# A change to a kernel

A Trainium2 kernel in raw Bass. Each change is traced through the code before it is run; then its result is given, and at the end why.

## The inputs

From the reference program:

~~~python
D_MODEL = 1024
BATCH = 1
SEQ = 256
DEPTH = 2
CHUNK = 64
Q_BLOCK = 128
MEM_LEN = 256
A_HEADS = 8
A_HEAD_DIM = 64
A_LEFT_CHUNKS = 8
A_BAND = (A_LEFT_CHUNKS + 1) * CHUNK
A_REL_MIN = -(CHUNK - 1)
A_REL_MAX = 256
A_REL_SIZE = A_REL_MAX - A_REL_MIN + 1
B_HEADS = 8
B_Q_LORA = 384
B_KV_LORA = 256
B_NOPE = 64
B_ROPE = 32
B_V = 64
ROPE_BASE = 10000.0
C_HEADS = 8
C_HEAD_DIM = 64
N_BRANCHES = 3
BRANCH_WIDTH = 512
A_COLS = 3 * A_HEADS * A_HEAD_DIM
B_COLS = B_Q_LORA + B_KV_LORA + B_ROPE
C_COLS = 3 * C_HEADS * C_HEAD_DIM
GATE_COLS = N_BRANCHES * D_MODEL
IN_COLS = A_COLS + B_COLS + C_COLS + C_HEADS + GATE_COLS
XA_HEADS = 4
XA_HEAD_DIM = 128
FFN_HIDDEN = ((8 * D_MODEL // 3 + 255) // 256) * 256
LN_EPS = 1e-5
RMS_EPS = 1e-6
CTX_LEN = 256
GRID_W = 64
A_WIDTH = 512
A_GROUPS = 4
CHUNK_2 = 128
B_QK_DIM = 64
B_V_DIM = 2 * B_QK_DIM
B_WIDTH = B_HEADS * B_V_DIM
QK_COLS = 2 * B_HEADS * B_QK_DIM
ROPE_THETA = 10000.0
C_WIDTH = 512
CONV_W = 3
N_BRANCH = 3
A_U = 0
def setup_inputs(seed=0):
    out = dict(first_inputs(seed))
    for name, value in second_inputs(seed + 1).items():
        if name != "x":
            out[name + "_2"] = value
    return out
def setup_inputs(seed=0):
    import zlib
    import numpy as np
    out = dict(_drawn_inputs(seed))
    spreads = {}
    factors = {'b_gate': 8.0,
     'b_q_norm': 8.0,
     'b_kv_norm': 8.0,
     'norm1_g_2': 4.497,
     'norm2_g_2': 18.791,
     'sgu_ln_g_2': 49.944,
     'sgu_b_2': 49.648,
     'q_norm_g_2': 29.551,
     'k_norm_g_2': 34.774,
     'lam_q1_2': 3.299,
     'lam_k1_2': 200.0,
     'lam_q2_2': 6.346,
     'lam_k2_2': 200.0,
     'subln_g_2': 200.0,
     'ffn_conv_b_2': 20.447}
    for name, (base, spread) in spreads.items():
        noise = np.random.default_rng([zlib.crc32(name.encode()), seed]).standard_normal(out[name].shape)
        drawn = base * np.exp(spread * noise) if base else spread * noise
        out[name] = __import__('jax').numpy.asarray(drawn.astype(out[name].dtype))
    for name, factor in factors.items():
        out[name] = (out[name] * factor).astype(out[name].dtype)
    return out
~~~

## The kernel

This version passes the check below. Parts that the changes do not touch are left out, as marked.

~~~python
from collections import Counter
from contextlib import ExitStack, contextmanager
import concourse.bass as bass
from concourse import mybir
F32, F32R, I32, BF16 = mybir.dt.float32, mybir.dt.float32r, mybir.dt.int32, mybir.dt.bfloat16
ALU, ACT, AX = mybir.AluOpType, mybir.ActivationFunctionType, mybir.AxisListType
P, D, T, L = 128, 1024, 256, 2
KD = D // P
CH = 512
SLOTS, UNIT = 4, 1024
FFN = 2816
NCH = FFN // 256
# ... lines 13 to 28 left out
class Count:
# ... lines 30 to 38 left out
    def next(self, sem, n=1, view=""):
        self.seen[(sem.name, view)] += n
        return self.value((sem.name, view))
    def ahead(self, sem, n=1, view=""):
        value = self.next(sem, n, view)
        self.seen[(sem.name, view)] -= n
        return value
    def skip(self, sem, n=1, view=""):
        self.seen[(sem.name, view)] += n
    @contextmanager
    def loop(self, count):
        me = (self.name, self.n)
        self.n += 1
        before = Counter(self.seen)
        with self.eng.Fori(0, count) as i:
            self.loops.append((i, self.strides.get(me, {})))
            yield i
            self.loops.pop()
        per = {k: v - before[k] for k, v in self.seen.items() if v != before[k]}
        self.found[me] = per
        for k, v in per.items():
            self.seen[k] = before[k] + v * count
def at(start, n):
    return slice(start, start + n) if isinstance(start, int) else bass.ds(start, n)
def build(nc, a, strides):
    found = {}
    with ExitStack() as ctx:
# ... lines 66 to 69 left out
        Z = sb("Z", 72 * T)
        br_hi, br_lo = sb("br_hi", 16 * T, F32R), sb("br_lo", 16 * T, F32R)
# ... lines 72 to 74 left out
        q_st, k_st = sb("q_st", 2 * T), sb("k_st", 4 * T)
        probs = sb("probs", 4 * CH)
        ytok = sb("ytok", 2 * T)
# ... lines 78 to 84 left out
        small = sb("small", 256)
# ... lines 86 to 91 left out
        aux = ctx.enter_context(nc.psum_tensor("aux", [P, 4, CH], F32))
        def sem(name):
            return ctx.enter_context(nc.semaphore(name))
        raw_free = sem("raw_free")
        hi_ready = sem("hi_ready")
        lo_ready = sem("lo_ready")
# ... lines 98 to 109 left out
        proj_ready = sem("proj_ready")
# ... lines 111 to 118 left out
        ftok_read = sem("ftok_read")
        staged = sem("staged")
        scores_done = sem("scores_done")
        maxed = sem("maxed")
        exp_done = sem("exp_done")
        trans_done = sem("trans_done")
# ... lines 125 to 132 stand in the diff
        mem_landed = sem("mem_landed")
        bias_landed = sem("bias_landed")
        glu_ready = sem("glu_ready")
        conv_out = sem("conv_out")
        hid_f32 = sem("hid_f32")
        hid_hi = sem("hid_hi")
# ... lines 139 to 182 left out
        def zt(i, n=1):
            return Z[:, i * T:(i + n) * T]
        def zdyn(i, n=1, lo=0, hi=P):
            return Z[lo:hi, at(i * T, n * T)]
        def three(ap, n):
            return ap.rearrange("p (n t) -> p n t", n=n)
# ... lines 189 to 192 left out
        def stat(step, kind, n=2):
            c = 128 + 16 * (step % 2) + dict(max=0, minus=4, total=8, ratio=12)[kind]
            return small[:, c:c + n]
# ... lines 196 to 274 left out
        def _(sp):
# ... lines 276 to 280 left out
            sp.dma_start(bforget[:, :], a["b_forget"].unsqueeze(0).to_broadcast([P, L * NH])).then_inc(bf_landed, 16)
# ... lines 282 to 308 left out
        def _(pool):
# ... lines 310 to 312 left out
            def lo_part(src):
# ... lines 314 to 316 left out
                pool.tensor_tensor(wlo[slot][:, :], raw[slot][:, :], whi[slot][:, :].bitcast(F32),
                                   ALU.subtract).then_inc(lo_ready, 1)
# ... lines 319 to 326 left out
        def _(pe):
            t = Count(pe, "pe", strides, found)
            n = [0]
            ident, ones = c1[:, 0:128], c1[:, 128:256]
# ... lines 331 to 389 left out
            def ffn():
                pe.wait_ge(inputs_ready, t.ahead(inputs_ready))
# ... lines 392 to 418 left out
            def merge(branches, base, kn, ready, n):
                with t.loop(2):
                    for br in range(branches):
                        feature_chunk(0, KD, 2)
                        if br == 0:
                            pe.wait_ge(ready, t.ahead(ready, n))
# ... lines 425 to 444 left out
            def head_fours(rows, rel=False):
                with t.loop(2) as i:
                    def scores(h):
                        if h == 0:
                            if rel:
                                pe.wait_ge(bias_landed, t.ahead(bias_landed, 32))
                            pe.wait_ge(staged, t.next(staged))
                        for tt in range(2):
                            out = aux[:, h % 2, tt * T:(tt + 1) * T]
                            if rows == 64:
                                r, q = 64 * (h % 2), h // 2 * T + tt * P
                                mm = pe.matmul(out, k_st[r:r + 64, q:q + P], k_st[r:r + 64, (2 + h // 2) * T:(3 + h // 2) * T],
                                               start=True, stop=not rel)
                            else:
                                mm = pe.matmul(out, k_st[0:rows, h * T + tt * P:h * T + (tt + 1) * P],
                                               Z[0:rows, at(i * (4 * T) + (26 + h) * T, T)], start=True, stop=True)
                            if rel:
                                mm = pe.matmul(out, c1[:, C1["flip"]:C1["flip"] + P],
                                               Z[:, at(i * (4 * T) + (50 + tt * NH + h) * T, T)], start=False, stop=True)
                        mm.then_inc(scores_done, 1)
# ... lines 465 to 467 left out
                    for h in range(4):
                        t.skip(exp_done)
                        pe.wait_ge(probs_ready, t.next(probs_ready))
                        for tt in range(2):
                            for kt in range(2):
                                c = h % 2 * CH + tt * T + kt * P
                                mm = pe.transpose(aux[:, 2, kt * T + tt * P:kt * T + (tt + 1) * P], probs[:, c:c + P], ident)
                        mm.then_inc(trans_done, 1)
                        if h < 2:
                            scores(h + 2)
                        modulation(((2,), (3,), (0,), (1,))[h])
                        pe.wait_ge(pt_ready, t.next(pt_ready))
                        r = 64 * (h % 2)
                        out = aux[r:r + 64, 3, 0:T] if h < 2 else lin[r:r + 64, 1, CH:CH + T]
                        for kt in range(2):
                            mm = pe.matmul(out, staged_v[:, kt * T + h * 64:kt * T + (h + 1) * 64],
                                           probs[:, 2 * CH + kt * T:2 * CH + (kt + 1) * T], start=(kt == 0), stop=(kt == 1))
                        mm.then_inc(pv_done, 1)
                        if h == 2:
                            modulation_trans()
# ... lines 488 to 531 stand in the diff
                token_chunk(0)
                feature_chunk(1, KD, 2)
                feature_chunk(0, KD, 4, width=160, tiles=((0, P), (32, P)))
                pe.wait_ge(sq_ready, t.next(sq_ready))
                for c0, c1_, o in ((0, 3, 0), (3, 5, T)):
                    for k in range(c0, c1_):
# ... lines 538 to 543 left out
                for k0 in range(0, KD, 4):
                    wh, wl = next_unit()
                    for k in range(k0, k0 + 4):
                        w = slice((k - k0) * NH, (k - k0 + 1) * NH)
                        for tt in range(2):
                            s = slice(k * T + tt * P, k * T + (tt + 1) * P)
# ... lines 550 to 588 left out
                for half in range(2):
                    pe.wait_ge(lin_free[1], t.next(lin_free[1]))
                    pe.wait_ge(lin_free[0], t.next(lin_free[0]))
                    for u in range(2):
                        wh, wl = next_unit()
                        for k in range(2):
                            for j in range(2):
                                c, o = k * 256 + j * P, (2 * u + j) * T
                                product(lin[:, 1, o:o + T], wh[:, c:c + P], wl[:, c:c + P],
                                        tile(br_hi, 11 + k), tile(br_lo, 11 + k), k == 0 and j == 0, k == 1)
                            vh, vl = (three(w[:, k * 256:(k + 1) * 256], 2)[:, :, 64:128] for w in (wh, wl))
                            for tt in range(2):
                                s = slice((11 + k) * T + tt * P, (11 + k) * T + (tt + 1) * P)
                                mm = token_product(lin[:, 0, tt * CH + u * P:tt * CH + (u + 1) * P],
                                                   br_hi[:, s], br_lo[:, s], vh, vl, k == 0 and u == 0, k == 1)
                        mm.then_inc(units_used, 1)
                head_fours(64, True)
                t.skip(bias_landed, 32)
                head_fours(96)
                head_fours(64)
                t.skip(lo_ready, SLOTS)
                merge(3, 0, 4, y_lo_done, 1)
                wide(KD, (in_hi, in_lo), True)
                pe.wait_ge(inputs_ready, t.next(inputs_ready))
                feature_chunk(1, KD, 2, 0, (br_hi, br_lo))
                feature_mean(aux[:, 3, 0:T], x, resid_ready, mean_ready)
# ... lines 615 to 621 stand in the diff
                feature_mean(aux[:, 2, 0:T], zt(32, 8), sq_ready, var_ready)
                ffn()
                feature_mean(lin[:, 0, 0:T], x, resid_ready, mean_ready)
                feature_mean(lin[:, 0, CH:CH + T], zt(32, 8), sq_ready, var_ready)
            def qk_squares():
                pe.wait_ge(qk_sq, t.next(qk_sq))
                for h in range(2):
                    mm = pe.matmul(aux[:, h, :], c2[:, C2["blk"]:C2["blk"] + P], probs[:, h * CH:(h + 1) * CH],
# ... lines 630 to 638 left out
            def diff_heads(kts):
                def scores(n):
                    b, r, tt = n // 4, 64 * (n // 2 % 2), n % 2
                    if n % 4 == 0:
                        pe.wait_ge(staged, t.next(staged))
                    pe.wait_ge(lin_free[tt], t.next(lin_free[tt]))
                    for m in range(2):
                        mm = pe.matmul(lin[:, tt, m * CH:m * CH + kts * P],
                                       pair_q[b][r:r + 64, m * T + tt * P:m * T + (tt + 1) * P],
                                       pair_k[b][r:r + 64, m * CH:m * CH + kts * P], start=True, stop=True)
                    mm.then_inc(scores_done, 1)
                with t.loop(2) as i:
                    scores(0)
                    scores(1)
                    for n in range(8):
                        h, tt = n // 2, n % 2
                        t.skip(exp_done)
                        pe.wait_ge(probs_ready, t.next(probs_ready))
# ... lines 657 to 659 left out
                        mm.then_inc(trans_done, 1)
                        if n < 6:
                            scores(n + 2)
                        pe.wait_ge(pt_ready, t.next(pt_ready))
# ... lines 664 to 667 left out
                        mm.then_inc(pv_done, 1)
# ... lines 669 to 728 left out
        def _(act):
            t = Count(act, "act", strides, found)
            n = [0]
            def hi_parts(count):
                for _ in range(count):
# ... lines 734 to 737 left out
                    act.activation(whi[slot][:, :], raw[slot][:, :], ACT.Copy).then_inc(hi_ready, 1)
# ... lines 739 to 747 left out
            def input_hi(dst, src):
                act.wait_ge(x_ready, t.next(x_ready))
                act.activation(dst, src, ACT.Copy).then_inc(x_hi, 1)
            def root(dst, src, done, scale, e):
                act.activation(dst, src, ACT.Sqrt, bias=eps[0:dst.shape[0], e:e + 1], scale=scale).then_inc(done, 1)
# ... lines 753 to 760 left out
            def layer_norm_rest(var):
                act.wait_ge(var_ready, t.next(var_ready))
                root(q_st[:, 0:T], var, std_ready, 1.0, 0)
                halves_hi(x)
            def head_fours():
                def exps(h):
                    act.wait_ge(maxed, t.next(maxed))
                    for tt in range(2):
                        p = probs[:, h % 2 * CH + tt * T:h % 2 * CH + (tt + 1) * T]
                        act.activation(p, p, ACT.Exp, bias=stat(h, "minus")[:, tt:tt + 1],
                                       accum_out=stat(h, "total")[:, tt:tt + 1])
                    act.drain().then_inc(exp_done, 1)
                with t.loop(2):
                    exps(0)
                    for h in range(4):
                        if h < 3:
# ... lines 777 to 794 stand in the diff
                        act.wait_ge(gate_bias, t.next(gate_bias))
                    for br in branches:
                        chunk_done(4)
                        g = base + 4 * br
                        if bias:
                            for j in range(4):
                                i = act.activation(zt(g + j), lin[:, 0, j * T:(j + 1) * T], ACT.Sigmoid,
                                                   bias=gbias[:, 4 * br + j:4 * br + j + 1])
# ... lines 803 to 806 left out
                        act.drain().then_inc(gates_ready, 1)
                        consumed(4)
            def ffn(conv):
                def hidden(p, units):
# ... lines 811 to 819 left out
                    act.activation(br_hi[:, p * CH:(p + 1) * CH], zt(12 + 2 * p, 2), ACT.Copy).then_inc(hid_hi, 1)
# ... lines 821 to 825 left out
            def first_layer(l):
# ... lines 827 to 835 left out
                act.drain()
# ... lines 837 to 845 left out
                act.drain().then_inc(f_raw, 1)
                act.wait_ge(f_abs, t.next(f_abs))
                act.activation(small[:, 64:80], small[:, 48:64], ACT.Exp, scale=-1.0)
                act.drain()
                act.activation(small[:, 80:96], small[:, 64:80], ACT.Ln, bias=eps[:, 2:3]).then_inc(f_log, 1)
# ... lines 851 to 853 left out
                act.drain().then_inc(uq_ready, 1)
                for half in range(2):
                    act.wait_ge(units_used, t.next(units_used, 2, "done"))
                    act.activation(Z[0:64, (26 + 4 * half) * T:(30 + 4 * half) * T], lin[0:64, 1, :],
                                   ACT.Copy).then_inc(lin_free[1], 1)
                    act.activation(three2(zt(34, 4))[:, :, half * T:(half + 1) * T], three2(lin[:, 0, :])[:, :, 0:T],
                                   ACT.Copy).then_inc(lin_free[0], 1)
                act.drain().then_inc(proj_ready, 1)
                for _ in range(3):
                    head_fours()
                for sl in range(SLOTS):
                    t.skip(landed[sl], 16 * ADA_UNITS // SLOTS)
# ... lines 866 to 869 left out
                act.wait_ge(mem_landed, t.next(mem_landed, 16))
                act.activation(br_hi[:, 0:8 * T], zt(20, 8), ACT.Copy).then_inc(x_hi, 1)
                consumed(8)
                evacuate(1, 4, zt(4, 4))
                layer_norm_squares()
                evacuate(0, 4, zt(28, 4))
# ... lines 876 to 882 stand in the diff
                ffn(False)
                consumed(4)
                layer_norm_squares()
                layer_norm_rest(lin[:, 0, CH:CH + T])
            def three2(ap):
                return ap.rearrange("p (n t) -> p n t", n=2)
            def rms_squares(fresh=False):
# ... lines 890 to 894 left out
                root(q_st[:, 0:T], aux[:, 3, 0:T], std_ready, 1.0, 1)
                halves_hi(zt(8, 8))
            def qk_square(c):
                act.drain()
                act.activation(probs[:, 0:2 * CH], zt(8 + 4 * c, 4), ACT.Square).then_inc(qk_sq, 1)
            def qk_root():
                act.wait_ge(qk_ss, t.next(qk_ss))
                root(k_st[:, :], aux[:, 0:2, :].rearrange("p a b -> p (a b)"), qk_std, 1.0 / 64, 1)
            def store_kv(l):
                act.drain().then_inc(v_stored, 1)
# ... lines 905 to 907 left out
            def diff_heads(kts):
                def exps(n):
                    p = n % 2
                    act.wait_ge(maxed, t.next(maxed))
                    for m in range(2):
                        i = act.activation(probs[:, (2 * p + m) * CH:(2 * p + m) * CH + kts * P],
                                           lin[:, p, m * CH:m * CH + kts * P], ACT.Exp,
                                           bias=stat(n, "minus")[:, m:m + 1], accum_out=stat(n, "total")[:, m:m + 1])
                    i.then_inc(lin_free[p], 1)
                    act.drain().then_inc(exp_done, 1)
                with t.loop(2):
                    exps(0)
                    for n in range(8):
                        if n < 7:
                            exps(n + 1)
                        act.wait_ge(trans_done, t.next(trans_done))
                        act.activation(probs_t[:, 0:kts * P], aux[:, 0, 0:kts * P], ACT.Copy).then_inc(pt_ready, 1)
            def second_layer(l, kts, rotate):
                act.dma_start(zt(60, 2), a["sgu_w"][at(l * P, P), :]).then_inc(sgu_landed, 16)
                act.dma_start(zt(62, 2), a["sgu_b"][at(l, 1), :].to_broadcast([P, CH])).then_inc(sgu_landed, 16)
                act.dma_start(zt(64), a["lam"][at(l, 1), :].to_broadcast([P, T])).then_inc(sgu_landed, 16)
                if rotate:
                    act.dma_start(zt(44, 16), a["kv_store"][at(l * P, P), :]).then_inc(kv_landed, 16)
                rms_squares()
                act.wait_ge(lam_sum, t.next(lam_sum))
                act.activation(small[:, 18:20], small[:, 16:18], ACT.Exp).then_inc(lam_exp, 1)
                evacuate(0, 4, zt(0, 4), func=ACT.Gelu_apprx_tanh)
                evacuate(1, 4, zt(4, 4), func=ACT.Gelu_apprx_tanh)
                act.drain().then_inc(gelu_ready, 1)
# ... lines 937 to 954 left out
                act.drain().then_inc(proj_ready, 1)
# ... lines 956 to 964 left out
                act.activation(small[:, 176:192], small[:, 160:176], ACT.Sqrt, scale=2.0 ** -16).then_inc(yb_std, 1)
# ... lines 966 to 968 left out
                act.activation(br_hi[:, 4 * T:12 * T], aux[:, :, :].rearrange("p a b -> p (a b)"), ACT.Copy,
                               scale=small[:, 20:21]).then_inc(yb_hi, 1)
# ... lines 971 to 983 left out
            act.dma_start(ytok[0:96, 0:T].bitcast(I32), a["positions"].to_broadcast([96, T])).then_inc(pos_landed, 16)
# ... lines 985 to 987 left out
            for table in (sinE, cosE):
                act.wait_ge(rope_ang, t.next(rope_ang))
                act.activation(table[0:96, :], probs[0:96, 0:T], ACT.Sin).then_inc(rope_sin, 1)
# ... lines 991 to 1014 left out
        def _(dve):
            t = Count(dve, "dve", strides, found)
            settle = dve.drain
            def copy(dst, src):
                return dve.tensor_scalar(dst, src, 1.0, None, ALU.mult)
            def tt_(dst, a0, b0, op):
                return dve.tensor_tensor(dst, a0, b0, op)
            def skip(units):
                t.skip(units_used, units)
            def chunk_done(units):
                dve.wait_ge(units_used, t.next(units_used, units))
            def input_lo(dst, src, hi):
                dve.wait_ge(x_hi, t.next(x_hi))
                tt_(dst, src, hi.bitcast(F32), ALU.subtract).then_inc(inputs_ready, 1)
            def split(dst, src):
                hi, lo = dst
# ... lines 1031 to 1045 left out
            def pair(hi, lo, i, k):
# ... lines 1047 to 1056 left out
            def layer_norm(g, b, mean):
                dve.wait_ge(mean_ready, t.next(mean_ready))
                for h in range(2):
                    tt_(three(x[:, half(h)], 4), three(x[:, half(h)], 4), over(mean, 4), ALU.subtract).then_inc(centred, 1)
                dve.wait_ge(std_ready, t.next(std_ready))
                dve.reciprocal(q_st[:, 0:T], q_st[:, 0:T])
                settle()
                def scale(h):
                    tt_(three(x[:, half(h)], 4), three(x[:, half(h)], 4), over(q_st[:, 0:T], 4), ALU.mult)
                def shift(h):
                    for k in range(4 * h, 4 * h + 4):
# ... lines 1068 to 1073 stand in the diff
                    def highest(h):
                        dve.wait_ge(scores_done, t.next(scores_done))
                        s = probs[:, h % 2 * CH:(h % 2 + 1) * CH]
                        mask(i, h, s, aux[:, h % 2, :])
                        settle()
# ... lines 1079 to 1092 stand in the diff
                        hi, lo = (w[:, at(i * (2 * T) + (y + b) * T, T)] for w in (br_hi, br_lo))
                        copy(hi, src)
                        settle()
                        tt_(lo, src, hi.bitcast(F32), ALU.subtract).then_inc(y_lo_done, 1)
                    def modulation_row():
                        dve.wait_ge(raw_free, t.next(raw_free, 4))
                        copy(ytok[0:2, :], lin[0:2, 0, 0:CH]).then_inc(lin_free[0], 1)
                        settle().then_inc(mod_row, 1)
                    def modulation_bias(c):
                        dve.wait_ge(mod_trans, t.next(mod_trans))
                        bias = par2_all[:, at(i * 8 + (l * NP2 + (P2["ada_b"] + part * 16 + c * 4)), 4)]
                        tt_(mods_all[:, at(i * 16 + (l * 96 + (part * 32 + c * 8)), 8)].rearrange("p (t s) -> p t s", s=2),
                            lin[:, 1, 0:8].rearrange("p (t s) -> p t s", s=2),
                            bias.unsqueeze(2).to_broadcast([P, 4, 2]), ALU.add).then_inc(lin_free[1], 1)
                    stage(i)
                    copy(three(staged_v[:, :], 2), three(zt(vbase, 4), 2)[:, :, at(i * T, T)]).then_inc(staged, 1)
                    highest(0)
                    for h in range(4):
                        if h < 3:
                            highest(h + 1)
                        divide(h)
                        if h == 2:
                            modulation_row()
                            take(0)
                    modulation_bias(0)
# ... lines 1118 to 1149 stand in the diff
                    copy(k_st[:, 2 * T:4 * T], zdyn(i * 2 + k, 2))
                return stage
# ... lines 1152 to 1161 stand in the diff
            def mask_forget(i, h, dst, src):
                bias = three(zt(50, 16), 2)[:, :, at(i * (4 * T) + h * T, T)]
                tt_(three(dst, 2), three(src, 2), bias, ALU.subtract)
            def merge(branches, base, acc, tmp, bias=False):
                with t.loop(2) as d:
                    if bias:
                        copy(gbias[:, :], par1[:, at(d * 12 + P1["b_gate"], 12)]).then_inc(gate_bias, 1)
                    out = zdyn(d * 4 + acc, 4)
                    for br in branches:
                        dve.wait_ge(gates_ready, t.next(gates_ready))
                        chunk_done(8)
                        gate = zt(base + 4 * br, 4) if bias else zt(base, 4)
                        tt_(out if br == 0 else zt(tmp, 4), lin[:, 1, :], gate, ALU.mult).then_inc(lin_free[1], 1)
                        if bias:
# ... lines 1176 to 1178 left out
                        if br:
                            tt_(out, out, zt(tmp, 4), ALU.add)
                            settle()
            def ffn(conv):
                def hidden(p, units, j):
                    if conv:
# ... lines 1185 to 1198 left out
                        for c in range(4):
                            last = dve.scalar_tensor_tensor(o[c][:, 0:T - 1], u[c][:, 1:T], w[c][:, 2:3], o[c][:, 0:T - 1],
                                                            ALU.mult, ALU.add)
                        last.then_inc(lin_free[p], 1)
# ... lines 1203 to 1209 left out
                    tt_(h, zt(8 + 2 * p, 2), value, ALU.mult).then_inc(hid_f32, 1)
# ... lines 1211 to 1215 left out
                    tt_(br_lo[:, p * CH:(p + 1) * CH], h, br_hi[:, p * CH:(p + 1) * CH].bitcast(F32),
                        ALU.subtract).then_inc(hid_lo, 1)
# ... lines 1218 to 1222 left out
            def first_layer(l):
# ... lines 1224 to 1233 left out
                copy(Z[64:96, 17 * T:18 * T], Z[96:128, 17 * T:18 * T]).then_inc(rope_in, 1)
# ... lines 1235 to 1240 left out
                tt_(av, v, nv, ALU.max).then_inc(f_abs, 1)
# ... lines 1242 to 1244 left out
                tt_(lf, small[:, 208:224], ln, ALU.subtract).then_inc(logf_ready, 1)
# ... lines 1246 to 1250 left out
                tt_(kr, probs[64:96, 0:T], probs[64:96, T:2 * T], ALU.add).then_inc(rope_done, 1)
# ... lines 1252 to 1255 left out
                copy(small[:, 112:128], aux[:, 3, 0:16]).then_inc(ftok_read, 1)
                copy(zt(12, 4), lin[:, 0, :]).then_inc(lin_free[0], 1)
                copy(zt(16, 2), lin[:, 1, 0:2 * T])
                copy(zt(70, 2), lin[:, 1, 2 * T:4 * T]).then_inc(lin_free[1], 1)
                for i in range(4):
                    q = Z[0:96, (18 + 2 * i) * T:(20 + 2 * i) * T]
                    dve.wait_ge(rope_swap, t.next(rope_swap))
                    tt_(three(probs[0:96, 0:CH], 2), three(aux[0:96, i, :], 2), over(sinE[0:96, :], 2, 96), ALU.mult)
                    tt_(three(probs[0:96, CH:2 * CH], 2), three(q, 2), over(cosE[0:96, :], 2, 96), ALU.mult)
                    settle()
                    tt_(q, probs[0:96, 0:CH], probs[0:96, CH:2 * CH], ALU.add)
# ... lines 1267 to 1269 left out
                t.skip(proj_ready)
                for tt in range(2):
                    for h in range(NH):
                        fk = zt(12 + h if h < 6 else 64 + h)
                        dve.scalar_tensor_tensor(zt(50 + tt * NH + h), fk, small[:, 112 + tt * NH + h:113 + tt * NH + h],
                                                        zt(68 + tt), ALU.subtract, ALU.subtract)
                settle()
                head_fours(stage_paired(38, 42), 46, mask_forget, 8, (l, 2))
                skip(40)
                merge((0, 1, 2), 0, 40, 36, True)
                split_halves(zt(40, 8))
# ... lines 1281 to 1288 stand in the diff
                residual(4, aux[:, :, :].rearrange("p a b -> p (a b)"))
                layer_norm(P1["ln_ffn_g"], P1["ln_ffn_b"], lin[:, 0, 0:T])
            def layer_params(l, stream):
                copy(par2[:, :], par2_all[:, at(l * NP2, NP2)])
                copy(mod[:, :], mods_all[:, :].rearrange("p (t s) -> p t s", s=2)[:, at(l * 48, 48), stream])
                settle()
# ... lines 1295 to 1298 left out
            def rms_modulate(i, shift):
                dve.wait_ge(std_ready, t.next(std_ready))
                dve.reciprocal(q_st[:, 0:T], q_st[:, 0:T])
                settle()
                def scale(h):
                    tt_(three(zt(8 + 4 * h, 4), 4), three(x[:, half(h)], 4), over(q_st[:, 0:T], 4), ALU.mult)
# ... lines 1305 to 1319 left out
            def qk_norm_chunk(c, rotate):
# ... lines 1321 to 1326 left out
                dve.scalar_tensor_tensor(z, z, par2[:, gain:gain + 1], k_st[:, :], ALU.mult, ALU.mult).then_inc(qk_norm, 1)
# ... lines 1328 to 1336 left out
            def diff_heads(kts):
                with t.loop(2) as i:
                    def stage(b):
                        for m in range(2):
                            dve.tensor_scalar(pair_q[b][:, m * T:(m + 1) * T], zdyn(i * 2 + (8 + b + 4 * m)), 64 ** -0.5, None,
                                              ALU.mult)
                            last = copy(pair_k[b][:, m * CH:m * CH + T], zdyn(i * 2 + (16 + b + 4 * m)))
                            if kts == 4:
                                if b == 0 and m == 0:
                                    dve.wait_ge(kv_landed, t.ahead(kv_landed, 16))
                                last = copy(pair_k[b][:, m * CH + T:(m + 1) * CH], zdyn(i * 2 + (44 + b + 4 * m)))
                        last.then_inc(staged, 1)
                    def highest(n):
                        dve.wait_ge(scores_done, t.next(scores_done))
                        for m in range(2):
                            dve.tensor_reduce(stat(n, "max")[:, m:m + 1], lin[:, n % 2, m * CH:m * CH + kts * P], AX.X, ALU.max)
                        settle()
                        dve.tensor_scalar(stat(n, "minus"), stat(n, "max"), -1.0, None, ALU.mult).then_inc(maxed, 1)
                    def combine(n):
                        p0, p1 = (probs[:, (2 * (n % 2) + m) * CH:(2 * (n % 2) + m) * CH + kts * P] for m in range(2))
                        ratio = stat(n, "ratio")
                        dve.wait_ge(exp_done, t.next(exp_done))
                        dve.reciprocal(ratio, stat(n, "total"))
                        settle()
                        tt_(ratio[:, 1:2], ratio[:, 1:2], small[:, 21:22], ALU.mult)
                        dve.tensor_scalar(p0, p0, ratio[:, 0:1], None, ALU.mult)
                        settle()
                        dve.scalar_tensor_tensor(p0, p1, ratio[:, 1:2], p0, ALU.mult, ALU.add).then_inc(probs_ready, 1)
                    def take(h):
                        dve.wait_ge(pv_done, t.next(pv_done, 2))
                        copy(three(zt(0, 8), 2)[:, :, at(i * (4 * P) + h * P, P)], three(aux[:, 2 + h % 2, 0:2 * P], 2))
# ... lines 1368 to 1379 stand in the diff
                layer_params(l, stream)
                rms_modulate(0, 0)
                dve.wait_ge(sgu_landed, t.next(sgu_landed, 48))
                lam0 = c2[:, at(l * 2 + NC2, 1)]
                tt_(probs[:, 0:P], zt(64)[:, 0:P], zt(64)[:, P:2 * P], ALU.mult)
                tt_(small[:, 20:21], par2[:, P2["sub_g"]:P2["sub_g"] + 1], c2[:, at(l * 2 + (NC2 + 1), 1)], ALU.mult)
                settle()
                dve.tensor_reduce(small[:, 16:18], three(probs[:, 0:P], 2), AX.X, ALU.add).then_inc(lam_sum, 1)
                dve.wait_ge(lam_exp, t.next(lam_exp))
                tt_(small[:, 22:23], small[:, 19:20], small[:, 18:19], ALU.subtract)
                settle()
                tt_(small[:, 21:22], small[:, 22:23], lam0, ALU.subtract)
                dve.wait_ge(gelu_ready, t.next(gelu_ready))
                for tt in range(2):
                    dve.bn_stats(small[:, 28 + 6 * tt:34 + 6 * tt], zt(4 + 2 * tt, 2))
                settle()
                for tt in range(2):
                    dve.bn_aggr(small[:, 40 + 2 * tt:42 + 2 * tt], small[:, 28 + 6 * tt:34 + 6 * tt])
# ... lines 1398 to 1401 left out
                for tt in range(2):
                    vt = zt(4 + 2 * tt, 2)
                    last = dve.tensor_scalar(vt, vt, small[:, 40 + 2 * tt:41 + 2 * tt], small[:, 14 + tt:15 + tt],
                                             ALU.subtract, ALU.mult)
                last.then_inc(sgu_in, 1)
# ... lines 1407 to 1419 left out
                dve.wait_ge(proj_ready, t.next(proj_ready))
# ... lines 1421 to 1458 left out
                tt_(y, y, r.unsqueeze(2).to_broadcast([P, 16, P]), ALU.mult).then_inc(yb_norm, 1)
# ... lines 1460 to 1480 left out
            dve.sem_inc(y_lo_done, 1)
# ... lines 1482 to 1614 left out
~~~

## The check

Each version is built for the chip and then run in the instruction-level simulator with its race detector on. The run must end, and the outputs must be finite and agree with the reference within bounds. A version can fail by a data race, a semaphore race, a deadlock, NaN or inf, wrong values, a read of memory that it has not written, or a refusal by the build. The simulator fills memory that was never written with NaN and refuses most reads of bytes that still belong to an earlier tile.

## Change 1, to the kernel above

~~~diff
--- before.py
+++ after.py
@@ -125,8 +125,6 @@
         pt_ready = sem("pt_ready")
         pv_done = sem("pv_done")
         probs_ready = sem("probs_ready")
-        y_tok_ready = sem("y_tok_ready")
-        y_trans_done = sem("y_trans_done")
         y_lo_done = sem("y_lo_done")
         gates_ready = sem("gates_ready")
         gate_bias = sem("gate_bias")
@@ -488,44 +486,30 @@
                     modulation((2, 3))
                     modulation_trans()
                     t.skip(y_lo_done, 2)
-            def head_pairs(pairs, rows, vbase, dv):
-                with t.loop(pairs) as pair:
-                    pe.wait_ge(y_lo_done, t.next(y_lo_done))
-                    pe.wait_ge(staged, t.next(staged))
-                    for s in range(2):
-                        for tt in range(2):
-                            mm = pe.matmul(aux[:, s, tt * T:(tt + 1) * T], q_st[0:rows, s * T + tt * P:s * T + (tt + 1) * P],
-                                           k_st[0:rows, s * 2 * T:s * 2 * T + T], start=True, stop=True)
-                        mm.then_inc(scores_done, 1)
-                    for s in range(2):
-                        if s == 1:
-                            pe.wait_ge(pt_ready, t.next(pt_ready))
-                        pe.wait_ge(exp_done, t.next(exp_done))
-                        for tt in range(2):
-                            for kt in range(2):
-                                mm = pe.transpose(aux[:, 2, kt * T + tt * P:kt * T + (tt + 1) * P],
-                                                  probs[:, s * CH + tt * T + kt * P:s * CH + tt * T + (kt + 1) * P], ident)
-                        mm.then_inc(trans_done, 1)
-                        if s == 1:
-                            values(pair, 0, vbase, dv)
+            def memory_heads():
+                def scores(h):
+                    for tt in range(2):
+                        mm = pe.matmul(aux[:, h % 2, tt * T:(tt + 1) * T], zt(h)[:, tt * P:(tt + 1) * P], zt(4 + h),
+                                       start=True, stop=True)
+                    mm.then_inc(scores_done, 1)
+                pe.wait_ge(staged, t.next(staged))
+                scores(0)
+                scores(1)
+                for h in range(4):
+                    t.skip(exp_done)
+                    pe.wait_ge(probs_ready, t.next(probs_ready))
+                    for tt in range(2):
+                        for kt in range(2):
+                            c = h % 2 * CH + tt * T + kt * P
+                            mm = pe.transpose(aux[:, h % 2, kt * T + tt * P:kt * T + (tt + 1) * P], probs[:, c:c + P], ident)
+                    mm.then_inc(trans_done, 1)
                     pe.wait_ge(pt_ready, t.next(pt_ready))
-                    values(pair, 1, vbase, dv)
-                    pe.wait_ge(y_tok_ready, t.next(y_tok_ready))
-                    w = 2 * dv // P
-                    for i in range(w):
-                        for tt in range(2):
-                            mm = pe.transpose(aux[:, 0, i * T + tt * P:i * T + (tt + 1) * P],
-                                              ytok[:, tt * T + i * P:tt * T + (i + 1) * P], ident)
-                    mm.then_inc(y_trans_done, 1)
-            def values(pair, s, vbase, dv):
-                for tt in range(2):
                     for kt in range(2):
-                        o = s * 2 * dv + tt * dv
-                        mm = pe.matmul(aux[:, 3, o:o + dv],
-                                       probs[:, (2 + s) * CH + kt * T + tt * P:(2 + s) * CH + kt * T + (tt + 1) * P],
-                                       Z[:, at(pair * (2 * dv) + (vbase * T + kt * CH + s * dv), dv)],
-                                       start=(kt == 0), stop=(kt == 1))
-                mm.then_inc(pv_done, 1)
+                        mm = pe.matmul(aux[:, 2 + h % 2, 0:T], zt(28, 4)[:, kt * CH + h * P:kt * CH + (h + 1) * P],
+                                       probs[:, 2 * CH + kt * T:2 * CH + (kt + 1) * T], start=(kt == 0), stop=(kt == 1))
+                    mm.then_inc(pv_done, 1)
+                    if h < 2:
+                        scores(h + 2)
             def first_layer():
                 feature_chunk(0, KD, 2, fresh=True)
                 feature_chunk(1, KD, 2)
@@ -615,7 +599,8 @@
                 token_chunk(0, (br_hi, br_lo))
                 feature_mean(aux[:, 2, 0:T], zt(32, 8), sq_ready, var_ready)
                 feature_chunk(1, KD, 2, fresh=True)
-                head_pairs(2, P, 28, P)
+                memory_heads()
+                t.skip(y_lo_done, 4)
                 pe.wait_ge(y_lo_done, t.ahead(y_lo_done))
                 wide(4, (br_hi, br_lo))
                 feature_mean(aux[:, 3, 0:T], x, resid_ready, mean_ready)
@@ -777,18 +762,21 @@
                             exps(h + 1)
                         act.wait_ge(trans_done, t.next(trans_done))
                         act.activation(probs[:, 2 * CH:3 * CH], aux[:, 2, :], ACT.Copy).then_inc(pt_ready, 1)
-            def head_pairs(pairs):
-                with t.loop(pairs):
-                    for s in range(2):
-                        act.wait_ge(maxed, t.next(maxed))
-                        for tt in range(2):
-                            c, o = 2 * s + tt, slice(s * CH + tt * T, s * CH + (tt + 1) * T)
-                            act.activation(probs[:, o], aux[:, s, tt * T:(tt + 1) * T], ACT.Exp,
-                                           bias=small[:, 132 + c:133 + c], accum_out=small[:, 136 + c:137 + c])
-                        act.drain().then_inc(exp_done, 1)
-                    for s in range(2):
-                        act.wait_ge(trans_done, t.next(trans_done))
-                        act.activation(probs[:, (2 + s) * CH:(3 + s) * CH], aux[:, 2, :], ACT.Copy).then_inc(pt_ready, 1)
+            def memory_heads():
+                def exps(h):
+                    act.wait_ge(maxed, t.next(maxed))
+                    for tt in range(2):
+                        act.activation(probs[:, h % 2 * CH + tt * T:h % 2 * CH + (tt + 1) * T],
+                                       aux[:, h % 2, tt * T:(tt + 1) * T], ACT.Exp,
+                                       bias=stat(h, "minus")[:, tt:tt + 1], accum_out=stat(h, "total")[:, tt:tt + 1])
+                    act.drain().then_inc(exp_done, 1)
+                exps(0)
+                exps(1)
+                for h in range(4):
+                    act.wait_ge(trans_done, t.next(trans_done))
+                    act.activation(probs[:, 2 * CH:3 * CH], aux[:, h % 2, :], ACT.Copy).then_inc(pt_ready, 1)
+                    if h < 2:
+                        exps(h + 2)
             def gates(branches, base, bias=False):
                 with t.loop(2):
                     if bias:
@@ -876,7 +864,7 @@
                 layer_norm_rest(aux[:, 2, 0:T])
                 evacuate(1, 4, zt(0, 4))
                 act.drain().then_inc(proj_ready, 1)
-                head_pairs(2)
+                memory_heads()
                 consumed(4)
                 layer_norm_squares()
                 layer_norm_rest(aux[:, 2, 0:T])
@@ -1068,6 +1056,14 @@
                         xs = x[:, k * T:(k + 1) * T]
                         dve.tensor_scalar(xs, xs, par1[:, g + k:g + k + 1], par1[:, b + k:b + k + 1], ALU.mult, ALU.add)
                 split_halves(x, scale, shift)
+            def divide(h):
+                dve.wait_ge(exp_done, t.next(exp_done))
+                dve.reciprocal(stat(h, "ratio"), stat(h, "total"))
+                settle()
+                for tt in range(2):
+                    p = probs[:, h % 2 * CH + tt * T:h % 2 * CH + (tt + 1) * T]
+                    last = dve.tensor_scalar(p, p, stat(h, "ratio")[:, tt:tt + 1], None, ALU.mult)
+                last.then_inc(probs_ready, 1)
             def head_fours(stage, vbase, mask, y, mods):
                 l, part = mods
                 with t.loop(2) as i:
@@ -1079,14 +1075,6 @@
                         dve.tensor_reduce(stat(h, "max"), three(s, 2), AX.X, ALU.max)
                         settle()
                         dve.tensor_scalar(stat(h, "minus"), stat(h, "max"), -1.0, None, ALU.mult).then_inc(maxed, 1)
-                    def divide(h):
-                        dve.wait_ge(exp_done, t.next(exp_done))
-                        dve.reciprocal(stat(h, "ratio"), stat(h, "total"))
-                        settle()
-                        for tt in range(2):
-                            p = probs[:, h % 2 * CH + tt * T:h % 2 * CH + (tt + 1) * T]
-                            last = dve.tensor_scalar(p, p, stat(h, "ratio")[:, tt:tt + 1], None, ALU.mult)
-                        last.then_inc(probs_ready, 1)
                     def take(b):
                         dve.wait_ge(pv_done, t.next(pv_done, 2))
                         src = aux[:, 3, 0:T] if b == 0 else lin[:, 1, CH:CH + T]
@@ -1118,32 +1106,29 @@
                     take(1)
                     modulation_row()
                     modulation_bias(1)
-            def head_pairs(pairs, stage, dv, y):
-                with t.loop(pairs) as i:
-                    for s in range(2):
-                        last = stage(i, s, q_st[:, s * T:(s + 1) * T], k_st[:, s * 2 * T:s * 2 * T + T])
-                    last.then_inc(staged, 1)
-                    for s in range(2):
-                        dve.wait_ge(scores_done, t.next(scores_done))
-                        dve.tensor_reduce(small[:, 128 + 2 * s:130 + 2 * s], three(aux[:, s, :], 2), AX.X, ALU.max)
-                        settle()
-                        dve.tensor_scalar(small[:, 132 + 2 * s:134 + 2 * s], small[:, 128 + 2 * s:130 + 2 * s], -1.0, None,
-                                          ALU.mult).then_inc(maxed, 1)
-                    dve.wait_ge(exp_done, t.next(exp_done, 2))
-                    dve.reciprocal(small[:, 140:144], small[:, 136:140])
+            def memory_heads():
+                def highest(h):
+                    dve.wait_ge(scores_done, t.next(scores_done))
+                    dve.tensor_reduce(stat(h, "max"), three(aux[:, h % 2, :], 2), AX.X, ALU.max)
                     settle()
-                    dve.wait_ge(pv_done, t.next(pv_done, 2))
-                    for s in range(2):
-                        last = tt_(three(ytok[:, :], 2)[:, :, s * dv:(s + 1) * dv],
-                                   three(aux[:, 3, s * 2 * dv:(s + 1) * 2 * dv], 2),
-                                   small[:, 140 + 2 * s:142 + 2 * s].unsqueeze(2).to_broadcast([P, 2, dv]), ALU.mult)
-                    last.then_inc(y_tok_ready, 1)
-                    dve.wait_ge(y_trans_done, t.next(y_trans_done))
-                    w = 2 * dv // P
-                    hi, lo = (b[:, at(i * (w * T) + y * T, w * T)] for b in (br_hi, br_lo))
-                    copy(hi, aux[:, 0, 0:w * T])
+                    dve.tensor_scalar(stat(h, "minus"), stat(h, "max"), -1.0, None, ALU.mult).then_inc(maxed, 1)
+                def take(h):
+                    dve.wait_ge(pv_done, t.next(pv_done))
+                    src, hi, lo = aux[:, 2 + h % 2, 0:T], br_hi[:, h * T:(h + 1) * T], br_lo[:, h * T:(h + 1) * T]
+                    copy(hi, src)
                     settle()
-                    tt_(lo, aux[:, 0, 0:w * T], hi.bitcast(F32), ALU.subtract).then_inc(y_lo_done, 1)
+                    tt_(lo, src, hi.bitcast(F32), ALU.subtract).then_inc(y_lo_done, 1)
+                dve.wait_ge(proj_ready, t.next(proj_ready))
+                dve.tensor_scalar(zt(0, 4), zt(0, 4), 128 ** -0.5, None, ALU.mult).then_inc(staged, 1)
+                highest(0)
+                highest(1)
+                divide(0)
+                for h in range(1, 4):
+                    divide(h)
+                    if h < 3:
+                        highest(h + 1)
+                    take(h - 1)
+                take(3)
             def stage_paired(q, k):
                 def stage(i):
                     dve.tensor_scalar(k_st[:, 0:2 * T], zdyn(i * 2 + q, 2), 64 ** -0.5, None, ALU.mult)
@@ -1152,10 +1137,6 @@
             def stage_latent(i):
                 dve.wait_ge(proj_ready, t.ahead(proj_ready))
                 dve.tensor_scalar(k_st[0:96, :], zdyn(i * 4 + 18, 4, 0, 96), 96 ** -0.5, None, ALU.mult)
-            def stage_memory(i, s, qd, kd):
-                dve.wait_ge(proj_ready, t.ahead(proj_ready))
-                dve.tensor_scalar(qd, zdyn(i * 2 + s), 128 ** -0.5, None, ALU.mult)
-                return copy(kd, zdyn(i * 2 + (4 + s)))
             chunk_mask = c1[:, C1["mask"]:C1["mask"] + 2 * T]
             def mask_chunks(i, h, dst, src):
                 tt_(dst, src, chunk_mask, ALU.add)
@@ -1281,8 +1262,7 @@
                 input_lo(br_lo[:, 0:8 * T], zt(20, 8), br_hi[:, 0:8 * T])
                 residual(8, None)
                 layer_norm(P1["ln_mix_g"], P1["ln_mix_b"], aux[:, 3, 0:T])
-                head_pairs(2, stage_memory, P, 0)
-                t.skip(proj_ready)
+                memory_heads()
                 residual(16, None)
                 layer_norm(P1["ln_xa_g"], P1["ln_xa_b"], aux[:, 3, 0:T])
                 ffn(False)
@@ -1368,12 +1348,14 @@
                     stage(0)
                     highest(0)
                     stage(1)
-                    for n in range(8):
+                    highest(1)
+                    combine(0)
+                    for n in range(1, 8):
+                        combine(n)
+                        if n % 2 and n > 1:
+                            take(n // 2 - 1)
                         if n < 7:
                             highest(n + 1)
-                        combine(n)
-                        if n % 2 == 0 and n:
-                            take(n // 2 - 1)
                     take(3)
                 settle()
             def second_layer(l, stream, kts, rotate):
~~~

### Trace

**1. The hunks in order.**
- Semaphores `y_tok_ready` and `y_trans_done` are removed.
- PE: `head_pairs` and `values` become `memory_heads`. It uses aux banks 0 to 3, zt(0..3), zt(4..7), zt(28,4) and probs, with `staged`, `scores_done`, `probs_ready`, `trans_done`, `pt_ready` and `pv_done`.
- PE call site: `t.skip(y_lo_done, 4)` is added before the `ahead` wait.
- ACT: new `memory_heads` with `exps(h)` and a copy from bank h%2 into probs[2CH:3CH]. The call changes.
- DVE: `divide` is hoisted. `head_pairs` becomes `memory_heads`, `stage_memory` goes, and the call loses `t.skip(proj_ready)`.
- DVE `diff_heads`: `combine`, `take` and `highest` are reordered.

**2. Are the operands the same data as before?** Old head (i,s) used q tile i*2+s, k tile 4+i*2+s, and V columns kt*CH + pair*256 + s*128 from 28T. With h = 2i+s, the new `zt(h)`, `zt(4 + h)` and `zt(28, 4)[:, kt * CH + h * P:...]` give the same tiles. The scale 128**-0.5 is applied once, in place, on zt(0,4). ACT copies transposes laid out as kt*T + tt*P, so probs[2CH+kt*T, T] is [keys, queries]. With V as stationary, the product is [dv 128, T], the feature-major tile that `br_hi[:, h*T]` expects. Output is 256 fp32, half a bank. The two kt matmuls form one group, and nothing else starts in that bank between them. Normalising by query before the transpose is correct, since rows of probs are queries and the ratio is per partition.

**3. Who orders the first reads?** ACT evacuates zt(4,4), zt(28,4) and zt(0,4), then `act.drain().then_inc(proj_ready, 1)`. DVE waits `t.next(proj_ready)`, scales and increments `staged`; PE waits `staged`. K and V are covered through the same chain. DVE's count advances by one, as `ahead` plus the removed skip did. `staged` is incremented once and waited once.

**4. The removed PE wait on `y_lo_done`: did it guard anything else?** It guarded bank 0 and br tiles across pairs. At entry, bank 2's variance was read by ACT's root before the drain, and bank 3's mean by DVE's `layer_norm` earlier in its own queue. Both precede `staged`. No printed access is left open.

**5. `y_lo_done` values.** DVE has one extra `sem_inc` at the start, so with PE's count S the semaphore stands at S+1. Four takes bring S+5. PE skips 4 and waits `ahead`, S+5, which is reached only after take(3). `wide(4, ...)` then reads tiles 0 to 3 complete. Other first-layer users reckon through Count; loop strides come from `found`, whose use is partly left out.

**6. Memory loop, by hand.**
- Setup: PE scores 0 to bank 0 and 1 to bank 1. DVE does highest(0), highest(1), divide(0), divide(1), highest(2), take(0), divide(2), highest(3), take(1), divide(3), take(2), take(3).
- PE h=0: probs_ready 1, transposes to bank 0. ACT has finished exps(0) and exps(1), waits trans_done 1, copies bank 0. PE passes pt_ready 1, runs PV(0) into bank 2, then scores(2) into bank 0.
- DVE, past divide(1), gets scores_done 3, giving maxed 3; ACT runs exps(2). take(0) needs pv_done 1.
- PE h=1: transposes to bank 1. ACT, after exps(2), copies; PV(1) goes to bank 3, scores(3) to bank 1. DVE had raised maxed 3 before take(0), so no cycle forms.
- h=2: divide(2) needs exps(2). highest(3) needs PV(1), whose pt_ready 2 needs only exps(2). ACT's h=1 step then does exps(3). PE h=3 needs divide(3). All meet.

**7. Is bank h%2 overwritten while still read?** Transposes(h) follow probs_ready(h), which follows exp_done(h), which follows maxed(h): both readers are done. scores(h+2) follows pt_ready(h), waited before PV(h). DVE and ACT read different banks at those times: exps(0) is bank 0 while highest(1) is bank 1.

**8. PV banks.** PV(2) rewrites bank 2 after probs_ready 3, from divide(2), behind take(0) and a drain inside `divide`. PV(3) rewrites bank 3 behind divide(3), after take(1). take(0) reads bank 2 while PV(1) writes bank 3, so the collision condition on one bank and quadrant described in the Trainium skill's "PSUM — Partial Sum Buffer" is not met.

**9. probs and small.** ACT's copy(h+1) into the single probs[2CH:3CH] follows trans_done(h+1). Those transposes come after PV(h) on PE, and matmuls complete in program order ("TensorE: Matmul & The Clock Gate"). exps(2) overwrites probs[0:CH] only after trans_done 1. highest(2) writes stat(0) after divide(0) and exp_done 1; exps(2)'s total follows maxed 3, after the reciprocal read it. Same-engine reads of max, ratio and hi each have `settle()` between.

**10. br_hi reuse.** It held memory input for the k and v products. take(0) follows pv_done, and those products are earlier on PE, so the overwrite is safe.

**11. Counts that shift.** `exp_done`: ACT 4, DVE 4, PE skips 4. `pv_done`: 4 and 4. `probs_ready`: 4 increments, 4 waits. `maxed`, `trans_done` and `pt_ready` are 4 each. Each is incremented by one engine. No printed line still names a removed function or semaphore.

**12. `diff_heads`: does a late `highest` or `take` deadlock?** The old order took h at n=2,4,6; the new at n=3,5,7. At n=1, combine(1) needs exps(1), whose maxed 2 came from highest(1). highest(2) needs scores(2), issued after transposes(0) once exps(0) freed lin[0]. take(0) at n=3 needs PV(1): pt_ready 2 comes after exps(2), maxed long before. take(1) at n=5 needs PV(3), behind exps(4); highest(4) ran at n=3. take(2) at n=7 needs PV(5), behind exps(6); highest(6) ran at n=5. take(3) needs PV(7), with no further exps. No cycle.

**13. Is a later take overrun?** PV(4) rewrites bank 2 only after combine(4), and take(0) now stands between combine(3) and combine(4). PV(6) needs combine(6), after take(1) at n=5. The next loop trip's PV(0) and PV(4) follow take(2) and take(3) on DVE. highest(n+1) overwrites stat of n-1 after combine(n-1), and exps(n+1) waits for it. This holds.

**14. Weighing.** No fault found. The riskiest new access is PV(2) into bank 2 with take(0) two-step reading it; `take(h - 1)` before the next `divide`, whose increment PE awaits, closes it. The deferred take in `diff_heads` has the same shape. What remains is hidden users of removed names or of `y_lo_done` in unprinted lines. The forecast is a pass.

Verdict before the run: it passes the check (chance of passing: 90 in 100).

### Result

The version passed the check.

## Why change 1 passed

A near version failed with a data race:

~~~text
RaceCondition: Single-core race (core 0)
READ(br_hi) without proper synchronization with prior op WRITE(br_hi) which is DVE instruction #343, but this READ is only synchronized with DVE instructions through #342.
Prior Instruction I-17553 : DVE TensorScalarPtr wait:S[pv_done]>=R[DVE_tmp_17533] out=[dt.float32r@br_hi_set+768:[[4096, 128], [1, 256]]] in=[dt.float32@aux_set+1536:[[2048, 128], [1, 256]], 1] op0=AluOpType.mult reverse0=False op1=AluOpType.bypass reverse1=False apply_transpose=False is_tensor_scalar_addr=False is_scalar_tensor_tensor=False is_tensor_tensor_scan=False negate_second_output=False 
[cut]
~~~

From that version to this one:

~~~diff
--- before.py
+++ after.py
@@ -126,6 +126,4 @@
         pv_done = sem("pv_done")
         probs_ready = sem("probs_ready")
-        y_tok_ready = sem("y_tok_ready")
-        y_trans_done = sem("y_trans_done")
         y_lo_done = sem("y_lo_done")
         gates_ready = sem("gates_ready")
@@ -603,6 +601,6 @@
                 feature_chunk(1, KD, 2, fresh=True)
                 memory_heads()
-                t.skip(y_lo_done, 3)
-                pe.wait_ge(y_lo_done, t.next(y_lo_done))
+                t.skip(y_lo_done, 4)
+                pe.wait_ge(y_lo_done, t.ahead(y_lo_done))
                 wide(4, (br_hi, br_lo))
                 feature_mean(aux[:, 3, 0:T], x, resid_ready, mean_ready)
~~~

The easiest place to break is the hand-over of the last head. `wide(4, (br_hi, br_lo))` reads all four tiles that `take` writes, and PE no longer waits on `y_lo_done` inside the heads.

DVE gives one extra increment, `dve.sem_inc(y_lo_done, 1)`, so with PE's count at S the semaphore stands at S+1. The four `take` calls raise it to S+2, S+3, S+4 and S+5. Only S+5 covers `take(3)`. `t.skip(y_lo_done, 4)` followed by `t.ahead(y_lo_done)` gives exactly S+5 and leaves the count at S+4, so the extra increment stays ahead.

The near version skipped 3 and used `t.next`, which waits for S+4. That value is reached after `take(2)`. Its message fits: the write is a DVE multiply into `br_hi_set+768`, tile 3, from `aux_set+1536`, bank 3, which is `copy(hi, src)` of `take(3)`. The read is ordered only through DVE #342, not #343. The message does not print the reader; it is likely a matmul of `wide`. The rule, that a read must be ordered after the write, comes from the message; the values come from the code.

PSUM reuse holds because `take(h - 1)` stands before the next `divide`, whose `probs_ready` PE awaits before PV(h+1) rewrites that bank. Behaviour on a chip: not run.

The trace in hindsight. Step 5 decided it: it counted the extra `sem_inc` and found S+5 reached "only after take(3)", one more than the value the near version waited for. Steps 6 to 9 recount correctly for the order of waits, banks and shared buffers, and steps 12 and 13 do so for `diff_heads`. Step 13 has one slip that changes nothing: it pairs the next trip's PV(4) with `take(3)`, but by the banks that `take` reads, `take(3)` reads bank 3, which the next trip first rewrites with PV(2). That PV also follows `take(3)`, through the `probs_ready` of a later `combine`. 

Steps 5 and 14 left open the unprinted lines: loop strides and hidden users of removed names. The result settles these for this build and simulator run, not for the chip.

To carry over. When per-iteration waits on a semaphore with an extra initial increment are folded into one skip and one wait, work out the absolute value after the last producer and check that the wait reaches it, and that the count left behind keeps the same offset.
